# A change to a kernel

A Trainium2 kernel in raw Bass. Each change is traced through the code before it is run; then its result is given, and at the end why.

## The inputs

From the reference program:

~~~python
D_MODEL = 2048
BATCH = 1
SEQ = 512
DEPTH = 1
P_DIM = 256
CONV_CH = 1024
CONV_WIDTH = 31
ATTN_HEADS = 8
ATTN_HEAD_DIM = 64
ATTN_V_DIM = 2 * ATTN_HEAD_DIM
Q_BLOCK = 128
N_BRANCHES = 2
PEER_HEADS = 8
PEER_N_KEYS = 128
PEER_N_EXPERTS = PEER_N_KEYS * PEER_N_KEYS
PEER_KEY_DIM = 256
PEER_HALF = PEER_KEY_DIM // 2
PEER_TOPK = 16
TOKEN_BLOCK = 128
LN_EPS = 1e-5
ALPHA = (2.0 * DEPTH) ** 0.25
BETA = (8.0 * DEPTH) ** -0.25
COL_CONV = 2 * CONV_CH
COL_Q = ATTN_HEADS * 2 * ATTN_HEAD_DIM
COL_K = ATTN_HEADS * 2 * ATTN_HEAD_DIM
COL_V = ATTN_HEADS * ATTN_V_DIM
COL_GATE = N_BRANCHES * D_MODEL
IN_COLS = COL_CONV + COL_Q + COL_K + COL_V + COL_GATE
SPLITS = (COL_CONV, COL_CONV + COL_Q, COL_CONV + COL_Q + COL_K, COL_CONV + COL_Q + COL_K + COL_V)
kernel_name = "hybrid_conv_diffattn_peer_deepnorm"
~~~

The reference program's inputs, by name, type and shape:

~~~text
x: float32 [1, 512, 2048]
p: float32 [1, 1, 512, 256]
w_in: float32 [1, 2048, 9216]
b_gate: float32 [1, 4096]
conv_dw_w: float32 [1, 31, 1, 1024]
conv_dw_b: float32 [1, 1024]
conv_ln_g: float32 [1, 1024]
conv_ln_b: float32 [1, 1024]
conv_w_out: float32 [1, 1024, 2048]
attn_lambda_q1: float32 [1, 64]
attn_lambda_k1: float32 [1, 64]
attn_lambda_q2: float32 [1, 64]
attn_lambda_k2: float32 [1, 64]
attn_subln_g: float32 [1, 128]
attn_w_o: float32 [1, 1024, 2048]
w_out: float32 [1, 2048, 2048]
ln1_g: float32 [1, 2048]
ln1_b: float32 [1, 2048]
peer_w_q: float32 [1, 2048, 2048]
peer_sub_keys: float32 [1, 8, 2, 128, 128]
peer_u: float32 [1, 16384, 2048]
peer_v: float32 [1, 16384, 2048]
ln2_g: float32 [1, 2048]
ln2_b: float32 [1, 2048]
ple_w_proj: float32 [1, 256, 2048]
ple_w_gate: float32 [1, 2048, 2048]
ple_b_gate: float32 [1, 2048]
~~~

## The kernel

This version passes the check below. Parts that the changes do not touch are left out, as marked.

~~~python
from contextlib import ExitStack
import concourse.bass as bass
from concourse import mybir
P = 128
F32 = mybir.dt.float32
F32R = mybir.dt.float32r
U32 = mybir.dt.uint32
ALU = mybir.AluOpType
ACT = mybir.ActivationFunctionType
AX = mybir.AxisListType
D = 2048
T = 512
TT = T // P
KD = D // P
CH = 1024
NH = 8
W = 31
NK = 128
TOPK = 16
PH = 8
ALPHA = 2.0 ** 0.25
LAM0 = 0.2
EPS = 1e-5
# ... lines 24 to 41 left out
NB = B8 + 2 * U8
NU = NB // 2
AHEAD = 4
FIRST_GATE_TAIL = 3 * NH
TD = T - P
NX = 32
TU = TD - NX
NJ = P // NX
NP = PH * TOPK
NRT = 6
PRE = 8
SOFT = 3
POST = PRE + 8 * NRT
RING = 4
NXP = NP // NJ
NUP = NXP + NP
N_TOP, N_REST = 4, 4
NCAND = N_TOP * TOPK + (TOPK - N_TOP) * N_REST
V_ROWS = [(0, 0, 0, 1, 2, 2, 2, 2), (1, 1, 1, 2, 1, 2, 1, 2), (1, 2, 1, 2, 1, 2, 1, 2), (1, 2, 1, 2, 1, 2, 1, 2),
          (1, 1, 1, 2, 1, 1, 1, 2), (1, 2, 1, 2, 1, 2, 1, 2), (1, 1, 1, 1, 0, 0, 0, 0)]
V_EARLY, V_LOOPED, V_EVE, V_LAST = 4, 4, 5, 6
V_PER = sum(V_ROWS[V_LOOPED])
V_START = [sum(sum(r) for r in V_ROWS[:n]) for n in range(V_EARLY + 1)]
V_START += [V_START[V_LOOPED] + 10 * V_PER]
V_START += [V_START[V_EVE] + sum(V_ROWS[V_EVE])]
assert V_START[V_LAST] + sum(V_ROWS[V_LAST]) == NUP
assert V_START[V_LOOPED] % 4 == 0 and 2 * V_PER % 4 == 0 and V_START[V_EARLY - 1] >= NXP
NTG = 24
TILE_DOTS = [j % 4 != 3 for j in range(32)]
POST_DOTS = [j % 5 != 4 and j < 20 for j in range(4 * (64 - POST))]
assert sum(TILE_DOTS) == NTG and NTG * NRT + sum(POST_DOTS) == NUP and NTG % RING == 0
assert NTG < NXP <= 2 * NTG
PUTS = 3 * NP
PUT_ROW = [6 + 150 * j // PUTS for j in range(PUTS)]
SUM_BLOCKS = 200
PUT_HEADS = [(a, h) for h in range(7) for a in (0, 1)]
PUT_HEADS += [(2, 0), (0, 7), (2, 1), (1, 7)] + [(2, h) for h in range(2, 8)]
PUT_ORDER = [(a, h * TOPK + k) for a, h in PUT_HEADS for k in range(TOPK)]
assert sorted(PUT_ORDER) == [(a, n) for a in range(TD // P) for n in range(NP)]
LEAD = 2
DVE_LO = B5 + 4 * PRE
C_BIAS, C_LNG, C_LNB, C_SLOPE, NCPAR = W, W + 1, W + 2, W + 3, W + 5
V_LN1G, V_LN1B, V_LN2G, V_LN2B, V_PLEB, V_BG, V_SUB = 0, 16, 32, 48, 64, 80, 112
NPV = 113
def build(nc, ws, xT, pT, cpar, pvec, lamT, keysT, u_tab, v_tab, out):
    out2 = out.rearrange("b t d -> (b t) d")
    gate_sp = nc.dram_tensor("gate_spill", (2 * KD, P, T), F32).ap()
    eg_sp = nc.dram_tensor("expert_spill", (NK, P, 2, TU), F32).ap()
    eg_flat = eg_sp.rearrange("k p c (t o) -> (k p c t) o", o=1)
    with ExitStack() as ctx:
        def sem(name):
            return ctx.enter_context(nc.semaphore(name))
        KB = 1024
        base = 16512
        size = 212832 - 64
        ctx.enter_context(nc.sbuf_tensor("arena", [P, size // 4], F32))
        def at(name, offset, shape, dt=F32):
            n = 4
            for s in shape[1:]:
                n *= s
            assert offset + n <= size, (name, offset + n, size)
            return nc.alloc_sbuf_tensor_at(name, shape, dt, offset=base + offset)
        o_raw, o_whi, o_wlo, o_ahi, o_alo, o_r, o_s, o_c = [
            k * KB for k in (0, 16, 32, 48, 80, 112, 144, 176)]
# ... lines 106 to 127 left out
        def small(name, shape, dt=F32):
            n = 4
            for s in shape[1:]:
                n *= s
            t = at(name, c[0], shape, dt)
            c[0] += (n + 31) // 32 * 32
            return t
        ident = small("ident", [P, P])
        ones = small("ones", [P, P])
        iota = small("iota", [P, NK])
        par = small("par", [P, NH, NCPAR])
        pv = small("pv", [P, NPV])
        lamv = small("lamv", [64, 4])
        lamp = small("lamp", [64, 2])
        lame = small("lame", [P, 2])
        nlam = small("nlam", [P, 1])
        sub8 = small("sub8", [P, 1])
        eps = small("eps", [P, 1])
        gcol = small("gcol", [P, TD // P])
        sel = small("sel", [P, NX])
        o_phase = c[0]
        glu = small("glu", [P, W - 1 + T])
        sg = small("sg", [P, T])
        sc = small("sc", [P, 2, T])
        aN = small("aN", [P, T])
        cur = small("cur", [P, NCPAR])
        nmx = small("nmx", [P, 2])
        sums = small("sums", [P, 2])
        rcp = small("rcp", [P, 2])
        rl = small("rl", [P, 1])
        ssq = small("ssq", [P, TT])
        rms = small("rms", [P, TT])
        rrms = small("rrms", [P, TT])
        assert c[0] <= o_phase + 12 * KB
        acc = sc[:, 0]
        o_after_ln = o_phase + 12 * KB
        c[0] = o_after_ln
        gout = small("gout", [P, 2, T])
        on = small("on", [P, T])
# ... lines 167 to 208 left out
        grcp = small("grcp", [P, TT * PH])
        assert c[0] <= o_s + 16 * KB
        c[0] = o_s + 16 * KB
        know = small("know", [P, 2, TT, PH, TOPK])
        bpos = small("bpos", [P, TT, PH, TOPK], U32)
        pick = small("pick", [P, 2, TT, PH, TOPK])
        gn = small("gn", [P, TT, PH, TOPK])
        pab = small("pab", [P, 4, 2 * NP], U32)
        assert c[0] <= o_c
        c[0] = o_after_ln
        pabf = small("pabf", [P, 4, 2 * NP])
        pij = small("pij", [P, 2, 2 * NP])
        term = small("term", [P, 2, 2 * NP])
        assert c[0] <= o_after_ln + 8 * KB
        c[0] = o_phase
        gd = small("gd", [P, NP])
        idf = small("idf", [P, NP])
        idx = small("idx", [P, NP], U32)
        hd = small("hd", [P, NP])
        xg = small("xg", [P, 2, NXP])
        hx = small("hx", [P, NXP])
        goff = small("goff", [P, TD // P, NP], U32)
        gval = small("gval", [P, TD // P, NP])
        o_route = c[0]
        gflat = small("gflat", [P, TD // P, NP])
        gone = small("gone", [P, TD // P, NP])
        same = small("same", [P, 3, NP])
        xsrc = small("xsrc", [P, 2, NP])
        c[0] = o_route
        hg = small("hg", [P, 2, 2, 2, TU])
        wt = small("wt", [P, 2, TU])
        o_route_end = c[0]
        c[0] = max(c[0], o_after_ln + 8 * KB)
        hst = small("hst", [P, 2, TU])
        msum2 = at("msum2", o_after_ln, [P, T])
        sqo = [sqe, at("sqo1", o_xr, [P, 2, T]), at("sqo2", o_after_ln + 4 * KB, [P, 2, T])]
        sqsum = [at("sqsum0", o_mt, [P, T]), at("sqsum1", o_mt, [P, T]), at("sqsum2", o_after_ln + 2 * KB, [P, T])]
        o_p = c[0]
        c[0] = o_p
        assert c[0] <= size
        c[0] = o_after_ln
        sig = small("sig", [P, 2, T])
        yT = small("yT", [P, 2, T])
        phi = at("phi", c[0], [P, 2, T], F32R)
        yn = small("yn", [P, 2, TT, P])
        assert c[0] >= o_p
        pin = at("pin", c[0], [P, 2, T])
        plo = small("plo", [P, 2, T], F32R)
        assert c[0] <= size
        ps = [ctx.enter_context(nc.psum_tensor(f"bank{i}", [P, T], F32)) for i in range(4)]
        quad = ctx.enter_context(nc.psum_tensor("quad", [P, D], F32))
# ... lines 260 to 293 left out
        evac2 = sem("evac2")
        gl_in = [sem("gl_in0"), sem("gl_in1")]
        mix_ok = sem("mix_ok")
        xr_in = [sem("xr_in0"), sem("xr_in1")]
        res_ok = sem("res_ok")
        keys_in = sem("keys_in")
        evac4 = sem("evac4")
        sc_full = sem("sc_full")
        sc_free = sem("sc_free")
        zero_out = sem("zero_out")
        soft_in = sem("soft_in")
        soft_exp = sem("soft_exp")
        offs_ok = sem("offs_ok")
        sum_ok = sem("sum_ok")
        put = [sem(f"put{a}") for a in range(TD // P)]
        evac5 = sem("evac5")
        gelu_out = [sem("gelu_out0"), sem("gelu_out1")]
        hg_first = [sem(f"hg_first{i}") for i in range(2)]
        hg_in = [sem(f"hg_in{i}") for i in range(2)]
        x1t_full = sem("x1t_full")
        x1e_full = sem("x1e_full")
        x1e_ok = sem("x1e_ok")
        x1t_ok = sem("x1t_ok")
        xsrc_ok = sem("xsrc_ok")
        xg_in = sem("xg_in")
        hx_ok = sem("hx_ok")
        hx_gelu = sem("hx_gelu")
        rows_used = sem("rows_used")
        rows_in = [sem(f"rows_in{i}") for i in range(RING)]
        dots_ok = sem("dots_ok")
        hd_gelu = sem("hd_gelu")
# ... lines 325 to 343 left out
        block = ctx.enter_context(nc.Block())
        @block.sync
        def _(sp):
            def load_unit(u, s):
                nxt = sp.snap(u + 2)
                for half in range(2):
                    sp.wait_ge(lo_done, 2 * u + (half + 1))
                    sp.dma_start(raw[:, s, half], ws[nxt, :, half]).then_inc(raw_in[2 * s + half], 16)
# ... lines 352 to 361 left out
            with sp.Fori(0, NK // 4) as i:
# ... lines 363 to 365 left out
                sp.dma_start(eg_sp[bass.ds(k4, 4), :, 1].rearrange("k p t -> p k t"),
                             zero[:].unsqueeze(1).broadcast_to((P, 4, TU))).then_inc(zero_out, 16)
            with sp.Fori(NK // 4, (U1 + U1T) // 2) as i:
                for s in range(2):
                    load_unit(2 * i + s, s)
            def load_gates(j, s):
                j = sp.snap(j)
                sp.dma_start(gl[:, s, 0], gate_sp[j]).then_inc(gl_in[s], 16)
                sp.dma_start(gl[:, s, 1], gate_sp[j + KD]).then_inc(gl_in[s], 16)
# ... lines 375 to 387 left out
            def load_x(j, s):
                j = sp.snap(j)
                sp.dma_start(xr[:, s], xT[:, j]).then_inc(xr_in[s], 16)
# ... lines 391 to 402 left out
            def expert_loads(first, n):
                with sp.Fori(0, n) as i:
                    for s in range(2):
                        load_unit(2 * i + first + (B4 // 2 + s), s)
            def load_hg(k, s):
                k2 = sp.snap(k * 2)
                sp.dma_start(hg[:, s], eg_sp[bass.ds(k2, 2)].rearrange("k p c t -> p k c t")
                             ).then_inc(hg_in[s], 16)
# ... lines 411 to 415 left out
            def group_loads(g, first=False, hg_pairs=4):
                for k in range(8):
                    if first and k == 1:
                        for s in range(2):
                            sp.wait_ge(gelu_out[s], 16 * U5 // 2)
                    load_unit(g * 8 + (B6 // 2 + k), k % 2)
                    if k % 2 == 1 and k // 2 < hg_pairs:
                        sp.wait_ge(wt_ok, g * 8 + (8 + k + 1))
                        load_hg(sp.snap(g * 4 + (6 + k // 2)), k // 2 % 2)
            group_loads(0, first=True)
            with sp.Fori(1, 14) as g:
                group_loads(g)
            group_loads(14, hg_pairs=2)
            for k in range(8):
                load_unit(B6 // 2 + 15 * 8 + k, k % 2)
            with sp.Fori(0, (U7 + U8) // 2 - 1) as i:
                for s in range(2):
                    load_unit(2 * i + (B7 // 2 + s), s)
            for s in range(2):
                sp.wait_ge(out_done[s], 16 * KD // 2)
        @block.gpsimd
        def _(pool):
            nc.gpsimd.memset(ones[:], 1.0)
            nc.gpsimd.memset(eps[:], EPS)
            nc.gpsimd.memset(zero[:], 0.0)
            nc.gpsimd.iota(gcol[:], [[P, TD // P]], base=TU, channel_multiplier=1,
                           allow_small_or_imprecise_dtypes=True)
            nc.gpsimd.memset(ident[:], 0.0)
            nc.gpsimd.memset(glu[:, 0:W - 1], 0.0)
            nc.gpsimd.iota(iota[:], [[1, NK]], base=0, channel_multiplier=0,
                           allow_small_or_imprecise_dtypes=True)
            nc.gpsimd.iota(nd[:], [[1, T]], base=-(T - P), channel_multiplier=-1,
                           allow_small_or_imprecise_dtypes=True)
            pool.drain()
            nc.gpsimd.affine_select(out=ident[:], in_=ident[:], compare_op=ALU.not_equal, fill=1.0,
                                    base=0, pattern=[[-1, P]], channel_multiplier=1)
            nc.gpsimd.affine_select(out=nd[:], in_=nd[:], compare_op=ALU.is_ge, fill=-1e30,
                                    base=T - P, pattern=[[-1, T]], channel_multiplier=1)
            pool.drain().then_inc(const_ok, 1)
            def lo_part(b, s):
                pool.wait_ge(hi_done, b + 1)
                nc.gpsimd.tensor_tensor(wlo[:, s], raw[:, s // 2, s % 2], whi[:, s].bitcast(F32),
                                        ALU.subtract).then_inc(lo_done, 1)
            def lo_parts(first, n):
                with pool.Fori(0, n // 4) as i:
                    for s in range(4):
                        lo_part(4 * i + (first + s), s)
            def sum_squares(i, n):
                for k in range(1, n, 2):
                    pool.wait_ge(ln[i]["sqr"], k + 1)
                    this = sqo[i][:, k // 2 % 2]
                    if k == 1:
                        ad = nc.gpsimd.tensor_copy(sqsum[i][:], this)
                    else:
                        pool.drain()
                        ad = nc.gpsimd.tensor_tensor(sqsum[i][:], sqsum[i][:], this, ALU.add)
                    ad.then_inc(ln[i]["sqr_sum"], 1)
            def spread_picks():
                pool.wait_ge(xsrc_ok, 1)
                for j in range(NJ):
                    pool.dma_start(xg[j * NX:(j + 1) * NX], xsrc[P - NX:P, :, j * NXP:(j + 1) * NXP]
                                   ).then_inc(xg_in, 16)
            def put_gate(a, n):
                if n == 0:
                    pool.wait_ge(zero_out, 16 * NK // 4)
                if n % TOPK == 0 and n:
                    pool.wait_ge(put[a], 16 * n)
                here = slice(0, min(P, TU - a * P))
                nc.gpsimd.indirect_dma_start(
                    eg_flat, bass.IndirectOffsetOnAxis(ap=goff[here, a, n:n + 1], axis=0),
                    gval[here, a, n:n + 1], None).then_inc(put[a], 16)
            def put_gates(n):
                these = [j for j in range(PUTS) if PUT_ROW[j] == n]
                if these:
                    pool.wait_ge(sum_ok, these[-1] + 1)
                for j in these:
                    put_gate(*PUT_ORDER[j])
            def gather_u():
                for n in range(NUP):
                    if n >= RING:
                        pool.wait_ge(rows_used, n - RING + 1)
                    if n == RING // 2:
                        pool.wait_ge(offs_ok, 1)
                    at_col = xg[:, 0, n:n + 1].bitcast(U32) if n < NXP else idx[:, n - NXP:n - NXP + 1]
                    nc.gpsimd.indirect_dma_start(
                        urows[:, n % RING], None, u_tab,
                        bass.IndirectOffsetOnAxis(ap=at_col, axis=0)).then_inc(rows_in[n % RING], 16)
                    put_gates(n)
            def first_gates():
                for a in range(TD // P):
                    pool.wait_ge(put[a], 16 * NP)
                for s in range(2):
                    pool.wait_ge(gelu_out[s], 16 * 6)
                for n in range(6):
                    if n >= 2:
                        pool.wait_ge(wt_ok, 2 * n - 2)
                    pool.dma_start(hg[:, n % 2], eg_sp[2 * n:2 * n + 2].rearrange("k p c t -> p k c t")
                                   ).then_inc(hg_first[n % 2], 16)
            def gather_v():
                pool.wait_ge(blk_done, B6)
                for n in range(NUP):
                    if n >= RING:
                        pool.wait_ge(rows_used, NUP + n - RING + 1)
                    at_col = xg[:, 0, n:n + 1].bitcast(U32) if n < NXP else idx[:, n - NXP:n - NXP + 1]
                    nc.gpsimd.indirect_dma_start(
                        vrows[:, n % RING], None, v_tab,
                        bass.IndirectOffsetOnAxis(ap=at_col, axis=0)).then_inc(rows_in[n % RING], 16)
            lo_parts(0, B4 + AHEAD)
            sum_squares(1, KD)
            lo_parts(B4 + AHEAD, DVE_LO - B4 - AHEAD)
            spread_picks()
            pool.wait_ge(xg_in, 16 * NJ)
            gather_u()
            first_gates()
            gather_v()
            pool.wait_ge(lo_done, B7)
            lo_parts(B7, AHEAD)
            sum_squares(2, KD)
            lo_parts(B7 + AHEAD, NB - B7 - AHEAD)
        @block.tensor
        def _(pe):
            def three(ps_out, hi, lo, xh, xl, first, last):
                pe.matmul(ps_out, hi, xh, start=first, stop=False)
                pe.matmul(ps_out, hi, xl, start=False, stop=False)
                return pe.matmul(ps_out, lo, xh, start=False, stop=last)
            def one_block(b, s, bank, half, wait_x=None, n=T):
                pe.wait_ge(lo_done, b + 1)
                for k in range(8):
                    kk = 8 * half + k
                    if wait_x is not None:
                        pe.wait_ge(wait_x, kk + 1)
                    t = slice(k * P, (k + 1) * P)
                    mm = three(ps[bank][:, 0:n], whi[:, s, t], wlo[:, s, t], ahi[:, kk, 0:n],
                               alo[:, kk, 0:n], kk == 0, kk == KD - 1)
                mm.then_inc(blk_done, 1)
            def norm_mean(i, total):
                pe.wait_ge(ln[i]["sum"], 1)
                pe.matmul(ps_x[:], ones[:], total[:], start=True, stop=True).then_inc(ln[i]["mean"], 1)
            def first_units(b, wait_x):
                for half in range(2):
                    pe.wait_ge(lo_done, b + half + 3)
                    for k in range(8):
                        pe.wait_ge(wait_x, 8 * half + k + 1)
                        t, kk = slice(k * P, (k + 1) * P), 8 * half + k
                        for u in range(2):
                            w = (b + 2 * u + half) % 4
                            mm = three(ps[u][:], whi[:, w, t], wlo[:, w, t], ahi[:, kk], alo[:, kk], kk == 0, kk == KD - 1)
                            if k == 7 and u == 0:
                                mm.then_inc(blk_done, 1)
                mm.then_inc(blk_done, 2)
            def norm_var(i, n):
                for k in range(0, n, 2):
                    pe.wait_ge(ln[i]["sqr"], k + 1)
                    pe.matmul(ps_o[:], ones[:], sqe[:, k // 2 % 2], start=(k == 0), stop=False
                              ).then_inc(ln[i]["sqr_used"], 1)
                pe.wait_ge(ln[i]["sqr_sum"], n // 2)
                pe.matmul(ps_o[:], ones[:], sqsum[i][:], start=False, stop=True).then_inc(ln[i]["sqr_used"], 1)
            def conv_var():
                pe.wait_ge(ln[0]["sqr_sum"], NH)
                pe.matmul(ps_o[:], ones[:], sqsum[0][:], start=True, stop=True).then_inc(ln[0]["sqr_used"], 1)
            pe.wait_ge(const_ok, 1)
            pe.wait_ge(lam_prod, 1)
            pe.matmul(ps_x[:, 0:2], ones[0:64, :], lamp[:], start=True, stop=True).then_inc(lam_sum, 1)
            def scores(h, b):
                if b == 0:
                    pe.wait_ge(evac1, 8 * h + 4)
                else:
                    pe.wait_ge(s_free, 4 * h + b)
                for m in range(2):
                    r = slice(64 * m, 64 * m + 64)
                    mm = pe.matmul(ps_s[m][:, 0:(b + 1) * P], qT[r, b * P:(b + 1) * P],
                                   kT[r, 0:(b + 1) * P], start=True, stop=True)
                mm.then_inc(s_full, 1)
            def turn_v(h):
                pe.wait_ge(evac1, 8 * h + 5)
                for k in range(TT):
                    mm = pe.transpose(ps_o[:, k * P:(k + 1) * P], vT[:, k * P:(k + 1) * P], ident[:])
                mm.then_inc(vtr_full, 1)
            def turn_a(h, b):
                pe.wait_ge(a_ok, 4 * h + b + 1)
                if b >= 2:
                    pe.wait_ge(aT_ok, 4 * h + b - 1)
                for k in range(b + 1):
                    mm = pe.transpose(ps_t[b % 2][:, k * P:(k + 1) * P], aN[:, k * P:(k + 1) * P], ident[:])
                mm.then_inc(t_full, 1)
            def weigh_v(h, b):
                if b == 0:
                    pe.wait_ge(vn_ok, h + 1)
                pe.wait_ge(aT_ok, 4 * h + b + 1)
                for k in range(b + 1):
                    mm = pe.matmul(ps_o[:, b * P:(b + 1) * P], aT[:, b % 2, k * P:(k + 1) * P],
                                   vn[:, k], start=(k == 0), stop=(k == b))
                if b == TT - 1:
                    mm.then_inc(o_full, 1)
            def turn_o(h):
                pe.wait_ge(on_ok, h + 1)
                for k in range(TT):
                    mm = pe.transpose(ps_x[:, k * P:(k + 1) * P], on[:, k * P:(k + 1) * P], ident[:])
                mm.then_inc(oT_full, 1)
            pe.wait_ge(setup_ok, 1)
            def head(h, first=False):
                for n in range(16):
                    if n % 2 == 0:
                        pe.wait_ge(evac1, 8 * h + n // 2 + 1)
                    one_block(16 * h + n, n % 4, n // 2 % 2, n % 2,
                              wait_x=x_pair if first and n < 2 else None)
                    if n == 4:
                        scores(h, 0)
# ... lines 624 to 659 left out
            def branch_unit(j, s, wait_x=False):
                for half, (xh, xl) in enumerate(((swhi, swlo), (oThi, oTlo))):
                    pe.wait_ge(lo_done, 2 * j + (B2 + half + 1))
                    for k in range(8):
                        if wait_x and half == 0:
                            pe.wait_ge(ln[0]["lo_ok"], k + 1)
                        t = slice(k * P, (k + 1) * P)
                        w = 2 * s + half
                        mm = three(ps[w][:], whi[:, w, t], wlo[:, w, t], xh[:, k], xl[:, k], k == 0, k == 7)
                    mm.then_inc(blk_done, 1)
# ... lines 670 to 677 left out
            def out_unit(j, s, first=False):
                if not first:
                    pe.wait_ge(res_ok, j - 1)
                for half in range(2):
                    one_block(2 * j + (B3 + half), 2 * s + half, s, half,
                              wait_x=mix_ok if first and s == 0 else None)
            pe.wait_ge(evac2, U2)
            out_unit(0, 0, first=True)
# ... lines 686 to 691 left out
            def key_scores(hc, s):
                pe.wait_ge(evac4, hc + 1)
                for a in range(TT):
                    mm = pe.matmul(ps_s[s][:, a * P:(a + 1) * P], qs[:, s, a * P:(a + 1) * P],
                                   keys[:, hc], start=True, stop=True)
                mm.then_inc(sc_full, 1)
            def query_pair(i, second=False):
                for s in range(2):
                    for half in range(2):
                        one_block(4 * i + (B4 + 2 * s + half), 2 * s + half, s, half)
                        if second and s == 0 and half == 0:
                            pe.wait_ge(sc_free, 1)
                            key_scores(0, 0)
                        if half == 0:
                            pe.wait_ge(sc_free, 2 * i + s)
                            key_scores(2 * i + (s - 1), 1 - s)
# ... lines 708 to 714 left out
            def expert_step(i):
                for s in range(2):
                    pe.wait_ge(evac5, i * 2 + (s + 1))
                    for half in range(2):
                        one_block(i * 4 + (B5 + 2 * s + half), 2 * s + half, s, half, n=TU)
# ... lines 720 to 734 left out
            def turn_rows():
                pe.wait_ge(yacc_ok, 1)
                pe.wait_ge(yx_used, 1)
                for q in range(4):
                    for k in range(4):
                        d = slice((4 * q + k) * P, (4 * q + k + 1) * P)
                        mm = pe.transpose(ps[4 + q][:, k * P:(k + 1) * P], yacc[:, d], ident[:])
                mm.then_inc(yacc_full, 1)
# ... lines 743 to 760 left out
            def sum_extra():
                pe.wait_ge(sel_ok, 1)
                pe.wait_ge(yx_ok, 1)
                for k in range(KD):
                    mm = pe.matmul(quad[:, k * NX:(k + 1) * NX], yx[:, k * P:(k + 1) * P], sel[:],
                                   start=True, stop=True)
                mm.then_inc(yx_full, 1)
# ... lines 768 to 775 left out
            def project(b, banks, free):
                pe.wait_ge(lo_done, b + 1)
                for j in range(4):
                    if free[j]:
                        pe.wait_ge(evac7, free[j])
                    for k in range(2):
                        t = slice((2 * j + k) * P, (2 * j + k + 1) * P)
                        mm = three(ps[banks[j]][:], whi[:, b % 4, t], wlo[:, b % 4, t],
                                   phi[:, k], plo[:, k], k == 0, k == 1)
                mm.then_inc(blk_done, 1)
# ... lines 786 to 792 left out
            def turn_y(m, s):
                pe.wait_ge(y_ok, m + 1)
                pe.wait_ge(yn_ok, m + 1)
                for a in range(TT):
                    mm = pe.transpose(ps_t[s][:, a * P:(a + 1) * P], yT[:, s, a * P:(a + 1) * P], ident[:])
                mm.then_inc(yT_full, 1)
            def ple_pair(i, second=False):
                for s in range(2):
                    pe.wait_ge(evac8, 2 * i + (s - 1))
                    for half in range(2):
                        one_block(4 * i + (B8 + 2 * s + half), 2 * s + half, s, half)
                        if second and s == 0:
                            pe.wait_ge(evac7, KD)
                            turn_y(half, half)
                        elif half == 0:
                            turn_y(2 * i + (s - 1), 1 - s)
# ... lines 809 to 817 left out
        def _(act):
            def hi_part(b, s, unit=None):
                nxt = b + AHEAD
                act.wait_ge(blk_done, b + 1)
                act.wait_ge(raw_in[s], unit)
                act.activation(whi[:, s], raw[:, s // 2, s % 2], ACT.Copy).then_inc(hi_done, 1)
            def step(b, s):
                hi_part(b, s, (b - s) * 4 + 32)
            def norm_squares(i, n, src):
                act.activation(std[:, 0:1], eps[:], ACT.Sqrt)
                for k in range(n):
# ... lines 829 to 831 left out
                    elif k >= 4:
                        act.wait_ge(ln[i]["sqr_sum" if k % 2 else "sqr_used"], k // 2 - 1)
                    to = sqe[:, k % 2] if i == 0 else (sqo[i] if k % 2 else sqe)[:, k // 2 % 2]
                    act.activation(to, src[:, k], ACT.Square).then_inc(ln[i]["sqr"], 1)
                act.wait_ge(ln[i]["sqr_used"], 1 if i == 0 else n // 2 + 1)
                act.activation(std[:], ps_o[:], ACT.Sqrt, bias=eps[:], scale=1.0 / (n * P)
                               ).then_inc(ln[i]["std_ok"], 1)
            def norm_affine(i, n, dst, hi, func, gain, bias, between=None):
                for k in range(n):
                    if between is not None:
                        between(k)
                    act.wait_ge(ln[i]["scaled"], k + 1)
                    act.activation(dst[:, k], nrm[:, k % 2], func, bias=bias(k), scale=gain(k)
                                   ).then_inc(ln[i]["affine"], 1)
                    act.drain()
                    act.activation(hi[:, k], dst[:, k], ACT.Copy).then_inc(ln[i]["hi_ok"], 1)
# ... lines 848 to 861 left out
            def softmax_exp(h, b):
                act.wait_ge(max_ok, 4 * h + b + 1)
                n = (b + 1) * P
                for m in range(2):
                    e = act.activation(sc[:, m, 0:n], sc[:, m, 0:n], ACT.Exp, bias=nmx[:, m:m + 1],
                                       accum_out=sums[:, m:m + 1])
                act.drain().then_inc(exp_ok, 1)
            def take_aT(h, b):
                act.wait_ge(t_full, 4 * h + b + 1)
                n = (b + 1) * P
                act.copy(aT[:, b % 2, 0:n], ps_t[b % 2][:, 0:n]).then_inc(aT_ok, 1)
            def take_gate(g, bank, slot):
                act.activation(gout[:, slot], ps[bank][:], ACT.Sigmoid, bias=pv[:, bass.ds(g + V_BG, 1)]
                               ).then_inc(evac1, 1)
                act.drain()
                act.dma_start(gate_sp[g], gout[:, slot]).then_inc(gate_out[slot], 16)
            def take_o(h):
                act.wait_ge(oT_full, h + 1)
                act.activation(oTf[:], ps_x[:], ACT.Copy, scale=sub8[:])
                act.drain()
                act.activation(oThi[:, h], oTf[:], ACT.Copy).then_inc(oT_hi, 1)
# ... lines 883 to 960 left out
            def expert_step(i, first=False):
                for s in range(4):
                    step(i * 4 + (B5 + s), s)
                    if s % 2 == 1:
                        u = s // 2
                        if not first:
                            act.wait_ge(gelu_out[u], i * 16)
                        act.activation(hst[:, u], ps[u][:, 0:TU], ACT.Gelu_apprx_tanh).then_inc(evac5, 1)
                        act.drain()
                        act.dma_start(eg_sp[i * 2 + u, :, 0], hst[:, u]).then_inc(gelu_out[u], 16)
            act.copy(x1e[:, :, TD:T].rearrange("p k (j t) -> p k j t", j=NJ),
                     res[:, :, TU:TD].unsqueeze(2).broadcast_to((P, KD, NJ, NX))).then_inc(x1e_ok, 1)
            expert_step(0, first=True)
            act.wait_ge(x1e_full, 1)
            act.copy(x1e[:, :, TD:T], quad[:].rearrange("p (k d) -> p k d", k=KD)).then_inc(x1e_ok, 1)
            expert_step(1)
            act.wait_ge(x1t_full, 1)
            act.copy(x1t[:, :, TD:T], quad[:].rearrange("p (k d) -> p k d", k=KD)).then_inc(x1t_ok, 1)
            with act.Fori(2, SOFT) as i:
                expert_step(i)
# ... lines 981 to 990 left out
            def cast_weights(g, k, q):
                act.wait_ge(wt_ok, g * 8 + (k + 1))
                act.activation(xwhi[q][:, k], wt[:, k % 2], ACT.Copy).then_inc(cast_ok, 1)
            def value_steps(g, q, last=False):
                for b in range(16):
                    step(g * 16 + (B6 + b), b % 4)
                    if b % 2 == 0 and not last:
                        if b == 0:
                            cast_weights(g + 1, 0, 1 - q)
                        if b < 14:
                            cast_weights(g + 1, b // 2 + 1, 1 - q)
# ... lines 1002 to 1006 left out
            def take_e(n, banks):
                for j in range(4):
                    act.wait_ge(blk_done, (B7 + 1, B7 + 2, B7 + 7, B7 + 8)[n])
                    act.copy(eT[:, 4 * n + j], ps[banks[j]][:]).then_inc(evac7, 1)
# ... lines 1011 to 1017 left out
            def take_y(m, s, first=False):
                act.wait_ge(yT_full, m + 1)
                if not first:
                    act.wait_ge(out_done[s], (m - s) * 8)
                act.copy(yn[:, s].rearrange("p a b -> p (a b)"), ps_t[s][:]).then_inc(yn_ok, 1)
                act.drain()
                act.dma_start(out2.rearrange("(a p) (j d) -> j p a d", p=P, d=P)[m], yn[:, s]
                              ).then_inc(out_done[s], 16)
            def ple_pair(i, first=False, last=False):
                for s in range(4):
# ... lines 1028 to 1035 left out
                    if s % 2 == 1:
                        u = s // 2
                        act.activation(sig[:, u], ps[u][:], ACT.Sigmoid,
                                       bias=pv[:, bass.ds(2 * i + (V_PLEB + u), 1)]).then_inc(evac8, 1)
            for s in range(2):
                if s == 0:
# ... lines 1042 to 1057 left out
        def _(dve):
# ... lines 1059 to 1074 left out
            def attention_weights(h, b):
# ... lines 1076 to 1082 left out
                dve.drain()
                dve.tensor_reduce(nmx[:], sc[:, :, 0:n], AX.X, ALU.max, negate=True).then_inc(max_ok, 1)
                dve.wait_ge(exp_ok, 4 * h + b + 1)
                dve.reciprocal(rcp[:], sums[:])
# ... lines 1087 to 1093 left out
                dve.scalar_tensor_tensor(aN[:, 0:n], sc[:, 0, 0:n], rcp[:, 0:1], sc[:, 1, 0:n],
                                         ALU.mult, ALU.add).then_inc(a_ok, 1)
            def o_low(h):
                dve.wait_ge(oT_hi, h + 1)
                dve.tensor_tensor(oTlo[:, h], oTf[:], oThi[:, h].bitcast(F32), ALU.subtract
                                  ).then_inc(oT_lo, 1)
# ... lines 1100 to 1133 left out
            def norm(i, n, src, after):
                dve.drain().then_inc(ln[i]["sum"], 1)
                dve.wait_ge(ln[i]["mean"], 1)
                for k in range(n):
                    dve.scalar_tensor_tensor(src[:, k], ps_x[:], -1.0 / (n * P), src[:, k],
                                             ALU.mult, ALU.add).then_inc(ln[i]["cent"], 1)
                if i == 0:
                    for k in range(n):
# ... lines 1142 to 1160 left out
            def after_conv(k):
                dve.tensor_tensor(swlo[:, k], conv[:, k], swhi[:, k].bitcast(F32), ALU.subtract
                                  ).then_inc(ln[0]["lo_ok"], 1)
            norm(0, NH, conv, after_conv)
            dve.wait_ge(zero_out, 16 * NK // 4)
            with dve.Fori(0, U2 // 2) as i:
                for s in range(2):
# ... lines 1168 to 1176 left out
                    dve.tensor_tensor(alo[:, 2 * i + s], mt[:], ahi[:, 2 * i + s].bitcast(F32),
                                      ALU.subtract).then_inc(mix_ok, 1)
            def residual_pair(i, first=False):
                for s in range(2):
                    dve.wait_ge(xr_in[s], 16 * i + 16)
                    dve.wait_ge(blk_done, 4 * i + (B3 + 2 * s + 2))
                    dve.scalar_tensor_tensor(res[:, 2 * i + s], xr[:, s], ALPHA, ps[s][:],
                                             ALU.mult, ALU.add).then_inc(res_ok, 1)
                    dve.drain()
                    if first and s == 0:
                        dve.tensor_copy(msum[:], res[:, 0])
                    else:
                        dve.tensor_tensor(msum[:], msum[:], res[:, 2 * i + s], ALU.add)
# ... lines 1190 to 1192 left out
            def after_ln1(k):
                dve.tensor_tensor(alo[:, k], res[:, k], ahi[:, k].bitcast(F32), ALU.subtract
                                  ).then_inc(ln[1]["lo_ok"], 1)
            norm(1, KD, res, after_ln1)
            def best16(vals, idx, a, b, free=None):
                for t in range(TT):
                    dve.max(vals[:, t, 0:8], a[:, t])
# ... lines 1200 to 1212 left out
            def add_pairs(first, n, m):
                at = first * TOPK
                dve.tensor_tensor(cand[:, :, at:at + n * m].rearrange("p t (a b) -> p t a b", a=n),
                                  top[:, 0, :, first:first + n].unsqueeze(3).broadcast_to((P, TT, n, m)),
                                  top[:, 1, :, 0:m].unsqueeze(2).broadcast_to((P, TT, n, m)), ALU.add)
# ... lines 1218 to 1302 left out
            dve.drain()
            dve.tensor_copy(goff[:].rearrange("p a n -> p (a n)"), gflat[:].rearrange("p a n -> p (a n)"))
            dve.drain().then_inc(offs_ok, 1)
            dve.wait_ge(xg_in, 16 * NJ)
            def lo_part(b, s):
                dve.wait_ge(hi_done, b + 1)
                dve.tensor_tensor(wlo[:, s], raw[:, s // 2, s % 2], whi[:, s].bitcast(F32),
                                  ALU.subtract).then_inc(lo_done, 1)
            def dot(n, m, s):
                dve.wait_ge(rows_in[s], 16 * m + 16)
                rows = urows[:, s].rearrange("p (k d) -> p k d", k=KD)
                dve.scalar_tensor_tensor(rows, rows, 1.0, x1t[:, :, TD:T], ALU.mult, ALU.mult,
                                         accum_out=hd[:, bass.ds(n, 1)]).then_inc(rows_used, 1)
            def extra_dot(n):
                dve.wait_ge(rows_in[n % RING], 16 * (n // RING) + 16)
                rows = urows[:, n % RING].rearrange("p (k d) -> p k d", k=KD)
                dve.scalar_tensor_tensor(rows, rows, 1.0, x1e[:, :, TD:T], ALU.mult, ALU.mult,
                                         accum_out=hx[:, n:n + 1]).then_inc(rows_used, 1)
                if n == NXP - 1:
                    dve.drain().then_inc(hx_ok, 1)
            def sum_gate(j):
                a, n = PUT_ORDER[j]
                here = slice(0, n // TOPK * TOPK + TOPK)
                dve.scalar_tensor_tensor(same[:, j % 3, here], gflat[:, a, here], gflat[:, a, n:n + 1], gone[:, a, here],
                                         ALU.is_equal, ALU.mult, accum_out=gval[:, a, n:n + 1]
                                         ).then_inc(sum_ok, 1)
            def sum_gates(block):
                dve.drain()
                for j in range(PUTS * block // SUM_BLOCKS, min(PUTS, PUTS * (block + 1) // SUM_BLOCKS)):
                    sum_gate(j)
            def expert_tile(t, extra=False):
                n = 0
                def next_dot():
                    nonlocal n
                    if extra and NTG * t + n < NXP:
                        extra_dot(NTG * t + n)
                    else:
                        dot(NTG * t + (n - NXP), NTG // RING * t + n // RING, n % RING)
                    n += 1
                for j, with_dot in enumerate(TILE_DOTS):
                    lo_part(32 * t + (DVE_LO + LEAD + j), (j + LEAD) % 4)
                    sum_gates(32 * t + j)
                    if with_dot:
                        next_dot()
# ... lines 1347 to 1367 left out
            def weights_product(g, k, ahead=False):
                s = k // 2 % 2
                dve.drain()
                if ahead:
                    dve.wait_ge(hg_first[s], g * 32 + 16 * (k // 4 + 1))
                else:
                    dve.wait_ge(hg_in[s], g * 32 + 16 * (k // 4 - 2))
                dve.tensor_tensor(wt[:, k % 2], hg[:, s, k % 2, 0], hg[:, s, k % 2, 1], ALU.mult).then_inc(wt_ok, 1)
            def weights_low(g, k, q):
                dve.wait_ge(cast_ok, g * 8 + (k - 7))
                dve.tensor_tensor(xwlo[q][:, k], wt[:, k % 2], xwhi[q][:, k].bitcast(F32), ALU.subtract
                                  ).then_inc(w_ok, 1)
            def weights_here(k):
                weights_product(0, k, ahead=True)
                dve.drain()
                dve.tensor_copy(xwhi[0][:, k], wt[:, k % 2])
                dve.drain()
                dve.tensor_tensor(xwlo[0][:, k], wt[:, k % 2], xwhi[0][:, k].bitcast(F32), ALU.subtract
                                  ).then_inc(w_ok, 1)
            def add_rows(r, m, s):
                dve.drain()
                dve.wait_ge(rows_in[s], 16 * m + (16 + 16 * NUP // RING))
                w = hd[:, bass.ds(r - NXP, 1)]
                dve.scalar_tensor_tensor(yacc[:], vrows[:, s], w, yacc[:], ALU.mult, ALU.add
                                         ).then_inc(rows_used, 1)
            def add_early(r):
                dve.drain()
                dve.wait_ge(rows_in[r % RING], 16 * (r // RING) + (16 + 16 * NUP // RING))
                n, rows = r % NXP, vrows[:, r % RING]
                y, w = (yx, hx[:, n:n + 1]) if r < NXP else (yacc, hd[:, n:n + 1])
                if n == 0:
                    dve.tensor_scalar(y[:], rows, w, None, ALU.mult).then_inc(rows_used, 1)
                else:
                    dve.scalar_tensor_tensor(y[:], rows, w, y[:], ALU.mult, ALU.add).then_inc(rows_used, 1)
                if r == NXP - 1:
                    dve.drain().then_inc(yx_ok, 1)
# ... lines 1404 to 1408 left out
            dve.wait_ge(blk_done, B6)
            dve.tensor_reduce(sel[:], ident[:].rearrange("p (j t) -> p t j", t=NX), AX.X, ALU.add).then_inc(sel_ok, 1)
            dve.wait_ge(hd_gelu, 1)
            dve.tensor_tensor(hd[:], hd[:], gd[:], ALU.mult)
            def add_values(g, q, kind, i=0):
# ... lines 1414 to 1420 left out
                for u in range(8):
# ... lines 1422 to 1460 left out
                    if last and u == 4:
                        dve.wait_ge(p_in, 16)
                        dve.tensor_copy(phi[:], pin[:])
                        dve.drain()
                        dve.tensor_tensor(plo[:], pin[:], phi[:].bitcast(F32), ALU.subtract).then_inc(p_ok, 1)
                    if last and u == 6:
                        dve.wait_ge(yacc_full, 1)
# ... lines 1468 to 1482 left out
            def after_ln2(k):
                dve.tensor_tensor(alo[:, k], res[:, k], ahi[:, k].bitcast(F32), ALU.subtract
                                  ).then_inc(ln[2]["lo_ok"], 1)
            norm(2, KD, res, after_ln2)
            with dve.Fori(0, U8 // 2) as i:
                for s in range(2):
                    dve.wait_ge(evac8, 2 * i + s + 1)
                    dve.tensor_tensor(sig[:, s], sig[:, s], eT[:, 2 * i + s], ALU.mult)
                    dve.drain()
                    dve.tensor_tensor(yT[:, s], sig[:, s], res[:, 2 * i + s], ALU.add).then_inc(y_ok, 1)
def kernel(**inputs):
    import numpy as np
# ... lines 1495 to 1497 left out
    def units(w):
        return w.reshape(2, 8, P, -1, P).transpose(3, 2, 0, 1, 4).reshape(-1, P, 2, 1024)
    win = units(a["w_in"][0])
    conv_v, conv_g = win[0:8], win[8:16]
    q, k, v, gates = win[16:24], win[24:32], win[32:40], win[40:72]
# ... lines 1503 to 1514 left out
    def chunks(x):
        return x.reshape(-1, P).T
# ... lines 1517 to 1532 left out
    order = ("ws", "xT", "pT", "cpar", "pvec", "lamT", "keysT", "u_tab", "v_tab")
    arrays = {n: np.ascontiguousarray(arrays[n]) for n in order}
    nc = bacc.Bacc("TRN2", target_bir_lowering=False, num_devices=1)
    args = [nc.dram_tensor(n, x.shape, F32, kind="ExternalInput").ap() for n, x in arrays.items()]
    args.append(nc.dram_tensor("y", (1, T, D), F32, kind="ExternalOutput").ap())
# ... lines 1538 to 1541 left out
~~~

## The check

Each version is built for the chip and then run in the instruction-level simulator with its race detector on. The run must end, and the outputs must be finite and agree with the reference within bounds. A version can fail by a data race, a semaphore race, a deadlock, NaN or inf, wrong values, a read of memory that it has not written, or a refusal by the build. The simulator fills memory that was never written with NaN and refuses most reads of bytes that still belong to an earlier tile.

## Change 1, to the kernel above

~~~diff
--- before.py
+++ after.py
@@ -71,13 +71,20 @@
 POST_DOTS = [j % 5 != 4 and j < 20 for j in range(4 * (64 - POST))]
 assert sum(TILE_DOTS) == NTG and NTG * NRT + sum(POST_DOTS) == NUP and NTG % RING == 0
 assert NTG < NXP <= 2 * NTG
-PUTS = 3 * NP
+LAST = TD // P - 1
+LANES = TU - LAST * P
+MOVES = LANES // NX
+NPL = NP * LANES // P
+assert LANES % NX == 0 and NP - NPL == NX and LANES + NX == P
+SUM_HEADS = [(a, h) for h in range(PH) for a in range(LAST + 1)]
+SUM_ORDER = [(a, h * TOPK + k) for a, h in SUM_HEADS for k in range(TOPK)]
+SUMS = len(SUM_ORDER) + NP - NPL
+SUM_BLOCKS = 150
+PUT_ORDER = [(a, n) for a, n in SUM_ORDER if a < LAST] + [(LAST, n) for n in range(NPL)]
+PUTS = len(PUT_ORDER)
+PUT_SUM = [SUMS + 1 if a == LAST else SUM_ORDER.index((a, n)) + 1 for a, n in PUT_ORDER]
+TILE_PUTS = [NP] * LAST + [NPL]
 PUT_ROW = [6 + 150 * j // PUTS for j in range(PUTS)]
-SUM_BLOCKS = 200
-PUT_HEADS = [(a, h) for h in range(7) for a in (0, 1)]
-PUT_HEADS += [(2, 0), (0, 7), (2, 1), (1, 7)] + [(2, h) for h in range(2, 8)]
-PUT_ORDER = [(a, h * TOPK + k) for a, h in PUT_HEADS for k in range(TOPK)]
-assert sorted(PUT_ORDER) == [(a, n) for a in range(TD // P) for n in range(NP)]
 LEAD = 2
 DVE_LO = B5 + 4 * PRE
 C_BIAS, C_LNG, C_LNB, C_SLOPE, NCPAR = W, W + 1, W + 2, W + 3, W + 5
@@ -86,8 +93,9 @@
 def build(nc, ws, xT, pT, cpar, pvec, lamT, keysT, u_tab, v_tab, out):
     out2 = out.rearrange("b t d -> (b t) d")
     gate_sp = nc.dram_tensor("gate_spill", (2 * KD, P, T), F32).ap()
-    eg_sp = nc.dram_tensor("expert_spill", (NK, P, 2, TU), F32).ap()
-    eg_flat = eg_sp.rearrange("k p c (t o) -> (k p c t) o", o=1)
+    eg_all = nc.dram_tensor("expert_spill", (NK * P * 2 * TU + P * NX, 1), F32).ap()
+    eg_sp = eg_all[0:NK * P * 2 * TU].rearrange("(k p c t) o -> k p c (t o)", k=NK, p=P, c=2)
+    eg_flat = eg_all
     with ExitStack() as ctx:
         def sem(name):
             return ctx.enter_context(nc.semaphore(name))
@@ -145,6 +153,7 @@
         eps = small("eps", [P, 1])
         gcol = small("gcol", [P, TD // P])
         sel = small("sel", [P, NX])
+        spare = small("spare", [P, NX])
         o_phase = c[0]
         glu = small("glu", [P, W - 1 + T])
         sg = small("sg", [P, T])
@@ -227,12 +236,14 @@
         hd = small("hd", [P, NP])
         xg = small("xg", [P, 2, NXP])
         hx = small("hx", [P, NXP])
-        goff = small("goff", [P, TD // P, NP], U32)
-        gval = small("gval", [P, TD // P, NP])
+        gates = small("gates", [P, 2, TD // P, NP])
+        goff, gval = gates[:, 0].bitcast(U32), gates[:, 1]
         o_route = c[0]
         gflat = small("gflat", [P, TD // P, NP])
         gone = small("gone", [P, TD // P, NP])
         same = small("same", [P, 3, NP])
+        twice = small("twice", [P, NX])
+        aside = small("aside", [P, NX])
         xsrc = small("xsrc", [P, 2, NP])
         c[0] = o_route
         hg = small("hg", [P, 2, 2, 2, TU])
@@ -306,6 +317,7 @@
         offs_ok = sem("offs_ok")
         sum_ok = sem("sum_ok")
         put = [sem(f"put{a}") for a in range(TD // P)]
+        packed = sem("packed")
         evac5 = sem("evac5")
         gelu_out = [sem("gelu_out0"), sem("gelu_out1")]
         hg_first = [sem(f"hg_first{i}") for i in range(2)]
@@ -440,6 +452,8 @@
             nc.gpsimd.memset(zero[:], 0.0)
             nc.gpsimd.iota(gcol[:], [[P, TD // P]], base=TU, channel_multiplier=1,
                            allow_small_or_imprecise_dtypes=True)
+            nc.gpsimd.iota(spare[:], [[1, NX]], base=NK * P * 2 * TU, channel_multiplier=NX,
+                           allow_small_or_imprecise_dtypes=True)
             nc.gpsimd.memset(ident[:], 0.0)
             nc.gpsimd.memset(glu[:, 0:W - 1], 0.0)
             nc.gpsimd.iota(iota[:], [[1, NK]], base=0, channel_multiplier=0,
@@ -478,17 +492,23 @@
             def put_gate(a, n):
                 if n == 0:
                     pool.wait_ge(zero_out, 16 * NK // 4)
-                if n % TOPK == 0 and n:
+                if n % TOPK == 0 and n and a < LAST:
                     pool.wait_ge(put[a], 16 * n)
-                here = slice(0, min(P, TU - a * P))
                 nc.gpsimd.indirect_dma_start(
-                    eg_flat, bass.IndirectOffsetOnAxis(ap=goff[here, a, n:n + 1], axis=0),
-                    gval[here, a, n:n + 1], None).then_inc(put[a], 16)
+                    eg_flat, bass.IndirectOffsetOnAxis(ap=goff[:, a, n:n + 1], axis=0),
+                    gval[:, a, n:n + 1], None).then_inc(put[a], 16)
+            def pack_last():
+                for r in range(MOVES):
+                    pool.dma_start(gates[LANES:P, :, LAST, r * NX:(r + 1) * NX],
+                                   gates[r * NX:(r + 1) * NX, :, LAST, NPL:NP]).then_inc(packed, 16)
+                pool.wait_ge(packed, 16 * MOVES)
             def put_gates(n):
                 these = [j for j in range(PUTS) if PUT_ROW[j] == n]
                 if these:
-                    pool.wait_ge(sum_ok, these[-1] + 1)
+                    pool.wait_ge(sum_ok, max(PUT_SUM[j] for j in these))
                 for j in these:
+                    if PUT_ORDER[j] == (LAST, 0):
+                        pack_last()
                     put_gate(*PUT_ORDER[j])
             def gather_u():
                 for n in range(NUP):
@@ -503,7 +523,7 @@
                     put_gates(n)
             def first_gates():
                 for a in range(TD // P):
-                    pool.wait_ge(put[a], 16 * NP)
+                    pool.wait_ge(put[a], 16 * TILE_PUTS[a])
                 for s in range(2):
                     pool.wait_ge(gelu_out[s], 16 * 6)
                 for n in range(6):
@@ -1320,15 +1340,35 @@
                                          accum_out=hx[:, n:n + 1]).then_inc(rows_used, 1)
                 if n == NXP - 1:
                     dve.drain().then_inc(hx_ok, 1)
+            def find_equal(j):
+                n = NPL + j - len(SUM_ORDER)
+                dve.scalar_tensor_tensor(same[:, j % 3, 0:NPL], gflat[:, LAST, 0:NPL], gflat[:, LAST, n:n + 1],
+                                         ones[:, 0:NPL], ALU.is_equal, ALU.mult, accum_out=twice[:, n - NPL:n - NPL + 1]
+                                         ).then_inc(sum_ok, 1)
+                if j < SUMS - 1:
+                    return
+                dve.drain()
+                dve.tensor_scalar(twice[:], twice[:], 1.0, None, ALU.min)
+                dve.tensor_tensor(aside[:], spare[:], gflat[:, LAST, NPL:NP], ALU.subtract)
+                dve.drain()
+                dve.tensor_tensor(aside[:], aside[:], twice[:], ALU.mult)
+                dve.drain()
+                dve.tensor_tensor(aside[:], aside[:], gflat[:, LAST, NPL:NP], ALU.add)
+                dve.drain()
+                dve.tensor_copy(goff[:, LAST, NPL:NP], aside[:])
+                dve.drain().then_inc(sum_ok, 1)
             def sum_gate(j):
-                a, n = PUT_ORDER[j]
-                here = slice(0, n // TOPK * TOPK + TOPK)
+                if j >= len(SUM_ORDER):
+                    find_equal(j)
+                    return
+                a, n = SUM_ORDER[j]
+                here = slice(0, NP if a == LAST else n // TOPK * TOPK + TOPK)
                 dve.scalar_tensor_tensor(same[:, j % 3, here], gflat[:, a, here], gflat[:, a, n:n + 1], gone[:, a, here],
                                          ALU.is_equal, ALU.mult, accum_out=gval[:, a, n:n + 1]
                                          ).then_inc(sum_ok, 1)
             def sum_gates(block):
                 dve.drain()
-                for j in range(PUTS * block // SUM_BLOCKS, min(PUTS, PUTS * (block + 1) // SUM_BLOCKS)):
+                for j in range(SUMS * block // SUM_BLOCKS, min(SUMS, SUMS * (block + 1) // SUM_BLOCKS)):
                     sum_gate(j)
             def expert_tile(t, extra=False):
                 n = 0
~~~

### Trace

1. Hunks in order.
   - Constants: LAST = 384//128 − 1 = 2, LANES = 352 − 256 = 96, MOVES = 3, NPL = 96, SUMS = 384 + 32 = 416, PUTS = 256 + 96 = 352, SUM_BLOCKS 200 → 150. Sum order and put order are now separate.
   - `eg_all`: flat DRAM tensor with 4096 spare elements; `eg_sp` is a view of it.
   - SBUF: `spare`, `twice` and `aside` are added; `gates` joins `goff` and `gval`.
   - Semaphore `packed`; an iota into `spare`.
   - Pool: `put_gate` loses its per-head wait when a is LAST, `pack_last` is new, `put_gates` waits by PUT_SUM, and `first_gates` waits by TILE_PUTS.
   - DVE: `find_equal` is new, and `sum_gate` sums over all of NP for a = LAST.

2. Space. `spare` adds 128 bytes before `o_phase`. The printed smalls total 1536 + 1152 + 480 + 7·32 + 128 = 3520. If they start at o_c = 180224 (the line setting `c` is left out), `o_phase` was 183744 and `o_after_ln` 196032. `phi` does not advance `c`, so `sig`, `yT`, `yn` and `plo` end at 212416, now 212544, against 212768. The route group is 5504 + 4608 + 256 + 1024 = 11392 from `o_phase`, under the 12288 where `pabf` begins. On that start it fits.

3. Is the DRAM view right? NK·P·2·TU = 11534336, the old size, and row-major k p c t is unchanged. The largest spare offset is 11534336 + 127·32 + 31 = 11538431, the last element of 11538432. All values lie under 2^24, so the fp32 arithmetic in `aside` is exact, as the Trainium skill's VectorE page requires for integers.

4. Who writes `spare` first? The Pool iota precedes the first `pool.drain()`, and `const_ok` follows the second. PE waits for `const_ok`, and DVE waits for PE's `ln[i]["mean"]` long before routing. This closes.

5. DVE chain. A block holds at most three sums (416/150 = 2.77), so `same[:, j % 3]` has three distinct slots between the drains of `sum_gates`. At j = 415 n = 127 and `twice` column 31 is written. A drain follows; `min` and the subtraction are independent of each other; drains separate the multiply, the add and the copy to `goff[:, LAST, 96:128]`. The last `dve.drain().then_inc(sum_ok, 1)` makes 417 = SUMS + 1. Operands are SBUF, [P, 96] against `ones[:, 0:96]`; every instruction is an existing kind.

6. Does Pool deadlock on the late sums?
   - First: j = 0 sits at row 6 and needs sum 1, done in block 0 (sums 0 and 1).
   - Middle: j = 255 sits at row 6 + 108 = 114 and needs SUM_ORDER index 367 + 1 = 368. Block 132 reaches 416·133//150 = 368, after 96 + 3 = 99 dots.
   - First LAST put: j = 256 sits at row 6 + 109 = 115 and needs 417. Block 149 (tile 4, j = 21) comes after 96 + 16 = 112 dots. Pool has issued row 115 after `rows_used` ≥ 112, and DVE reaches block 149 using rows 0 to 111 only.
   - Last: j = 351 sits at row 155, below NUP = 160.
   No cycle.

7. Packing. For r = 0, 1, 2, lanes 32r to 32r+31, columns 96 to 127, both planes, move to lanes 96 to 127, columns 32r to 32r+31. Every source and destination was last written by DVE before `sum_ok` 417, which Pool awaits before `pack_last`. Pool then waits for the full `packed` count of 48, which satisfies the DMA page's full-count rule. DMA keeps the offset bits, and dim 0 alone carries partitions. The source columns are disjoint from the destination columns. No race is found here.

8. Reuse by `hg`. Its bytes cover `twice` and `aside`. `first_gates` runs after Pool has passed 417, behind DVE's drain, and after puts of 2048, 2048 and 1536 have been counted. This closes.

9. What order have the scatters into DRAM? Tiles 0 and 1 keep `pool.wait_ge(put[a], 16 * n)` at each head. For tile 2 the line is now `if n % TOPK == 0 and n and a < LAST`, so its 96 scatters are issued with no completion wait on one another. Columns from different heads of one token can hold the same expert; the cumulative sums over equal offsets exist for that case.

10. Does the redirection remove such repeats? `find_equal` compares only n = 96 to 127 against `gflat[:, LAST, 0:NPL]`. A pick of head 6 or 7 that repeats a pick of heads 0 to 5 goes to its own spare address, so a packed lane never repeats an unpacked lane's address, not even inside one DMA. Two repeats remain:
    - heads 0 to 5 among themselves: column 3 and column 20 of lane 5 with one expert give one address in two scatters;
    - head 6 against head 7: lane 32r+p, columns 96+c and 96+c', c < 16 ≤ c', go out in scatters 32r+c and 32r+c'.
    A per-head wait would separate both pairs, since each lies in different groups of 16 columns. That wait is what tile 2 lost.

11. Could another wait order them? `rows_used` orders Pool behind DVE reads of gathered rows, a different DMA. `rows_in` is not waited on by Pool. The gather completions that DVE saw say nothing of a put. The DMA page of the Trainium skill states that two DMAs through one engine or queue are not ordered and that only the completion semaphore orders them. The two writes are unordered until `first_gates`.

12. Are the values affected? For a = LAST `here` is `slice(0, NP)`, so both writers hold the same complete sum, added in the same order. Either landing last gives the right number, so wrong values do not follow. What remains is two unordered writes of equal data to the same DRAM bytes.

13. Do the inputs reach it? If each head picks 16 of 16384 roughly at random, a head pair shares 256/16384 = 1/64 of a pick per token. Fifteen pairs over 96 tokens give about 22 repeats, plus one or two from heads 6 and 7. Some repeat is very likely, though not proved by the printed lines. Tiles 0 and 1 write other tokens and keep their waits.

14. Weighing. Space, counts, indices, packing and progress all close, and the numbers come out right. One fault stands: tile 2's repeated addresses are written by scatters that no semaphore orders. It is met if the detector compares the addresses an indirect DMA really touches; if it passes over them, the equal values would let the run agree. The forecast is a data race in DRAM, with considerable doubt because the values agree.

Verdict before the run: it fails with a data race (chance of passing: 47 in 100).

### Result

The version failed with a data race.

~~~text
RaceCondition: Single-core race (core 0)
WRITE(expert_spill) without proper synchronization with prior op WRITE(expert_spill) that updates put2 to 448, but this WRITE only waited on put2 >= 384. Both are SDMA packets (numbered per (queue, engine) ring, over the whole run, in the order their producers registered them): prior is packet #417 on SWDGE queue 0 (qPoolDynamic) engine 13; current is packet #427 on SWDGE queue 0 (qPoolDynamic) engine 13: same ring (engine 13), but no packet from #417 up to (not including) #427 carries DMB or WB, and a bit on the later packet itself orders nothing before it. Remedy: DMB or WB on the earlier pa [cut]
Prior Instruction I-2580 :  PL DMACopy out=[dt.float32@expert_spill_set:[[1, 11538432], [1, 1]]] in=[dt.float32@gates_143_set+667:[[768, 128], [1, 1]], dt.uint32@gates_143_set+283:[[768, 128], [1, 1]], R[Pool_last_index_2578]] queue=qPoolDynamic mode=Copy oob_is_err=True cce_op=AluOpType.bypass single_packet=False ant_dge_precooked=False  update:S[put2]+=16
Current Instruction I-2616 :  PL DMACopy out=[dt.float32@expert_spill_set:[[1, 11538432], [1, 1]]] in=[dt.float32@gates_143_set+674:[[768, 128], [1, 1]], dt.uint32@gates_143_set+290:[[768, 128], [1, 1]], R[Pool_last_index_2614]] queue=qPoolDynamic mode=Copy oob_is_err=True cce_op=AluOpType.bypass single_packet=False ant_dge_precooked=False  update:S[put2]+=16
~~~

## Trying a fix

Steps 9 to 11 found this. Both instructions are tile 2 scatters: in prior, value offset 667 is column 27 (head 1), counted by put2 at 448; in current, 674 is column 34 (head 2), which needs 512 but has only 384. The `a < LAST` condition removed that wait.

~~~diff
--- before.py
+++ after.py
@@ -493,5 +493,5 @@
                 if n == 0:
                     pool.wait_ge(zero_out, 16 * NK // 4)
-                if n % TOPK == 0 and n and a < LAST:
+                if n % TOPK == 0 and n:
                     pool.wait_ge(put[a], 16 * n)
                 nc.gpsimd.indirect_dma_start(
~~~

Tile 2 now waits for 256, 512 and so on before each group of 16 columns. Within a group, each unpacked lane holds one head and each packed lane only head 6 or only head 7. Repeats between packed and unpacked lanes go to unique spare addresses, so a group names no address twice. The awaited scatters are already issued, so no cycle arises. The remaining risk is a later fault that the stopped run had not reached, such as in the final counts or the reuse by `hg`. Chance of passing: 88 in 100.

The patched version passed the check.

The run confirms that the restored waits clear the race and that nothing else fails the check; the patched version was not run on a chip. The patch cures the fault. It gives up only tile 2's scatters running on without waits between groups of 16 columns; packing and redirection stay. The 384 in the message is no wait on `put2` in the code: it stands for columns 0 to 23, the puts of rows up to 124. Before row 129 Pool waits for `rows_used` ≥ 126, hence for gather 125, which completes after those puts. Column 27 is in row 126, too late to be covered.

## Why change 1 failed

The DMA page of the Trainium skill gives the rule: sharing an engine or queue orders no writes, so two scatters that can name one address need a completion wait between them. The per-head wait on `put[a]` protected tile 2 before the change. On a chip (not run) the two writes are unordered, but `slice(0, NP if a == LAST` gives both the same sum, so the value survives: only the checker objects.

The trace in hindsight. Steps 9 and 10 decided it: the dropped per-head wait and repeats between heads. Step 11 is false in "The gather completions that DVE saw say nothing of a put" and "unordered until `first_gates`": the DMA page's strongly ordered increments, through `rows_used`, leave only nearby puts open. Step 10's example is wrong as a racing pair: column 3 is row 116 and column 20 row 123, where Pool has waited for `rows_used` ≥ 120. Gather 119 completes after the puts of rows up to 118, so that pair is ordered. For the same reason step 14 is too broad in "scatters that no semaphore orders": that holds only for the close repeats. Step 13's 22 repeats are therefore not all races. The result settles two doubts: the inputs contain a close repeat, and the detector compares touched addresses and ignores equal values. Step 2 rested on a guessed start of `c`; the patched version's pass shows that the layout is accepted.

To carry over. When a wait between indirect scatters is removed, check whether two nearby scatters can name one address, and trace what other DMA completions on the same engines already order. Equal data does not excuse the pair to this race detector.
